# Mixer step schedule: gate-projection matmuls split into partial accumulations woven between the GLA and sample-state steps, with the later steps moved earlier

A Trainium2 kernel in raw Bass, reviewed for correctness before it was run.

## The reference

~~~python
import functools
import jax, jax.numpy as jnp
from jax import lax
import numpy as np
D_MODEL = 1024
BATCH = 1
SEQ = 512
DEPTH = 2
DEC_BATCH = 8
DEC_SEQ = 4
PAST_LEN = 2048
PAGE_SIZE = 128
MIX_WIDTH = D_MODEL
HEAD_DIM = 64
GLA_HEADS = 4
GLA_DV = (MIX_WIDTH // 2) // GLA_HEADS
GLA_DK = GLA_DV // 2
GLA_QK_W = GLA_HEADS * GLA_DK
GLA_V_W = GLA_HEADS * GLA_DV
GATE_RANK = 16
GATE_NORM = 16.0
GLA_CHUNK = 64
SWA_HEADS = (MIX_WIDTH - GLA_V_W) // HEAD_DIM
SWA_KV_HEADS = 2
SWA_GROUP = SWA_HEADS // SWA_KV_HEADS
SWA_Q_W = SWA_HEADS * HEAD_DIM
SWA_KV_W = SWA_KV_HEADS * HEAD_DIM
WINDOW = 128
ROT_DIM = HEAD_DIM // 4
ROPE_THETA = 500000.0
D_FF = 2816
EPS = 1e-6
IN_SPLITS = (GLA_QK_W, GLA_QK_W, GLA_V_W, GLA_V_W, GATE_RANK, SWA_Q_W, SWA_KV_W, SWA_KV_W)
IN_WIDTH = 2 * GLA_QK_W + 2 * GLA_V_W + GATE_RANK + SWA_Q_W + 2 * SWA_KV_W
kernel_name = 'hymba_gla_swa_macaron_step'
def rmsnorm(x, g):
    xf = x.astype(jnp.float32)
    y = xf * lax.rsqrt(jnp.mean(xf * xf, axis=-1, keepdims=True) + EPS)
    return (y * g.astype(jnp.float32)).astype(x.dtype)
def swiglu(h, w_gu, w_down):
    gate, up = jnp.split(h @ w_gu, 2, axis=-1)
    return (jax.nn.silu(gate) * up) @ w_down
def rope_partial(x, pos):
    half = ROT_DIM // 2
    inv = jnp.power(jnp.float32(ROPE_THETA), -jnp.arange(half, dtype=jnp.float32) * (2.0 / ROT_DIM))
    ang = pos.astype(jnp.float32)[:, None] * inv[None, :]
    cos = jnp.cos(ang)[None, :, None, :].astype(x.dtype)
    sin = jnp.sin(ang)[None, :, None, :].astype(x.dtype)
    x1 = x[..., :half]
    x2 = x[..., half:ROT_DIM]
    return jnp.concatenate([x1 * cos - x2 * sin, x2 * cos + x1 * sin, x[..., ROT_DIM:]], axis=-1)
def gla_chunked(q, k, v, g, s0):
    B, L, H, _ = q.shape
    C = min(GLA_CHUNK, L)
    n = -(-L // C)
    pad = n * C - L
    def blocks(t):
        t = jnp.pad(t.astype(jnp.float32), ((0, 0), (0, pad), (0, 0), (0, 0)))
        return t.reshape(B, n, C, H, t.shape[-1]).transpose(1, 0, 3, 2, 4)
    causal = jnp.tril(jnp.ones((C, C), dtype=bool))
    def step(S, inp):
        qc, kc, vc, gc = inp
        b = jnp.cumsum(gc, axis=-2)
        b_last = b[..., -1:, :]
        qb = qc * jnp.exp(b)
        att = jnp.where(causal, jnp.einsum('bhid,bhjd->bhij', qb, kc * jnp.exp(-b)), 0.0)
        o = jnp.einsum('bhij,bhjv->bhiv', att, vc) + jnp.einsum('bhid,bhdv->bhiv', qb, S)
        S = jnp.exp(b_last[..., 0, :])[..., None] * S + jnp.einsum('bhjd,bhjv->bhdv', kc * jnp.exp(b_last - b), vc)
        return S, o
    S, o = lax.scan(step, s0.astype(jnp.float32), (blocks(q), blocks(k), blocks(v), blocks(g)))
    o = o.transpose(1, 0, 3, 2, 4).reshape(B, n * C, H, -1)[:, :L]
    return o, S
def sink_attention(q, k, v, q_pos, k_pos, sinks):
    B, N, Q = q.shape[:3]
    qg = q.reshape(B, N, Q, SWA_KV_HEADS, SWA_GROUP, HEAD_DIM)
    s = jnp.einsum('bnqhgd,bnkhd->bnhgqk', qg, k, preferred_element_type=jnp.float32) * (HEAD_DIM ** -0.5)
    qp = q_pos[:, :, None]
    kp = k_pos[:, None, :]
    mask = (kp <= qp) & (kp > qp - WINDOW) & (kp >= 0)
    s = jnp.where(mask[None, :, None, None], s, -jnp.inf)
    sink = sinks.astype(jnp.float32).reshape(SWA_KV_HEADS, SWA_GROUP)[:, :, None, None]
    m = jnp.maximum(jnp.max(s, axis=-1, keepdims=True), sink)
    p = jnp.exp(s - m)
    probs = p / (jnp.sum(p, axis=-1, keepdims=True) + jnp.exp(sink - m))
    o = jnp.einsum('bnhgqk,bnkhd->bnqhgd', probs.astype(v.dtype), v)
    return o.reshape(B, N * Q, SWA_HEADS * HEAD_DIM)
def swa_prompt(q, k, v, sinks):
    B, L = q.shape[:2]
    nb = L // WINDOW
    qb = q.reshape(B, nb, WINDOW, SWA_HEADS, HEAD_DIM)
    def ctx(t):
        tp = jnp.pad(t, ((0, 0), (WINDOW, 0), (0, 0), (0, 0))).reshape(B, nb + 1, WINDOW, SWA_KV_HEADS, HEAD_DIM)
        return jnp.concatenate([tp[:, :-1], tp[:, 1:]], axis=2)
    q_pos = jnp.arange(L).reshape(nb, WINDOW)
    k_pos = jnp.concatenate([q_pos - WINDOW, q_pos], axis=1)
    out = sink_attention(qb, ctx(k), ctx(v), q_pos, k_pos, sinks)
    wb = min(WINDOW, L)
    return out, k[:, L - wb:], v[:, L - wb:]
def swa_sample(q, k, v, sinks, *, k_buf, v_buf, pos):
    wb = k_buf.shape[1]
    k_all = jnp.concatenate([k_buf.astype(k.dtype), k], axis=1)
    v_all = jnp.concatenate([v_buf.astype(v.dtype), v], axis=1)
    k_pos = jnp.concatenate([PAST_LEN - wb + jnp.arange(wb), pos])[None]
    out = sink_attention(q[:, None], k_all[:, None], v_all[:, None], pos[None], k_pos, sinks)
    return out, k_all[:, -wb:], v_all[:, -wb:]
def layer(x, pos, gla_s0, swa_fn, p):
    (n1, ffn1_gu, ffn1_down, n_mix, w_in, w_a2, b_a, gla_g, sinks, swa_g, w_out, n2, ffn2_gu, ffn2_down) = p
    x = x + 0.5 * swiglu(rmsnorm(x, n1), ffn1_gu, ffn1_down)
    h = rmsnorm(x, n_mix)
    B, L, _ = h.shape
    offs = np.cumsum(IN_SPLITS)[:-1].tolist()
    qg, kg, vg, rg, a_low, qs, ks, vs = jnp.split(h @ w_in, offs, axis=-1)
    def heads(t, nh):
        return t.reshape(B, L, nh, -1)
    log_a = jax.nn.log_sigmoid((a_low @ w_a2 + b_a).astype(jnp.float32)) / GATE_NORM
    o_g, s_new = gla_chunked(heads(qg, GLA_HEADS) * (GLA_DK ** -0.5), heads(kg, GLA_HEADS),
                             heads(vg, GLA_HEADS), heads(log_a, GLA_HEADS), gla_s0)
    o_g = o_g * lax.rsqrt(jnp.mean(o_g * o_g, axis=-1, keepdims=True) + EPS)
    o_g = (o_g.reshape(B, L, GLA_V_W) * gla_g.astype(jnp.float32)
           * jax.nn.silu(rg.astype(jnp.float32))).astype(x.dtype)
    qs = rope_partial(heads(qs, SWA_HEADS), pos)
    ks = rope_partial(heads(ks, SWA_KV_HEADS), pos)
    vs = heads(vs, SWA_KV_HEADS)
    o_s, k_keep, v_keep = swa_fn(qs, ks, vs, sinks)
    o_s = rmsnorm(o_s, swa_g)
    x = x + jnp.concatenate([o_g, o_s.astype(x.dtype)], axis=-1) @ w_out
    x = x + 0.5 * swiglu(rmsnorm(x, n2), ffn2_gu, ffn2_down)
    return x, s_new.astype(gla_s0.dtype), k_keep, v_keep
def setup_inputs(seed: int = 0) -> dict:
    key = jax.random.key(seed)
    ks = jax.random.split(key, 24)
    f32 = jnp.float32
    win_buf = min(WINDOW, PAST_LEN)
    def nrm(k, shape, scale):
        return jax.random.normal(k, shape, f32) * scale
    def gain(k, shape):
        return 1.0 + 0.02 * jax.random.normal(k, shape, f32)
    return {
        'x_prompt': nrm(ks[0], (BATCH, SEQ, D_MODEL), 1.0),
        'x_sample': nrm(ks[1], (DEC_BATCH, DEC_SEQ, D_MODEL), 1.0),
        'state_gla': nrm(ks[2], (DEPTH, DEC_BATCH, GLA_HEADS, GLA_DK, GLA_DV), 0.5),
        'cache_swa_k': nrm(ks[3], (DEPTH, DEC_BATCH, win_buf, SWA_KV_HEADS, HEAD_DIM), 1.0),
        'cache_swa_v': nrm(ks[4], (DEPTH, DEC_BATCH, win_buf, SWA_KV_HEADS, HEAD_DIM), 1.0),
        'norm_ffn1': gain(ks[5], (DEPTH, D_MODEL)),
        'w_ffn1_gu': nrm(ks[6], (DEPTH, D_MODEL, 2 * D_FF), D_MODEL ** -0.5),
        'w_ffn1_down': nrm(ks[7], (DEPTH, D_FF, D_MODEL), D_FF ** -0.5),
        'norm_mix': gain(ks[8], (DEPTH, D_MODEL)),
        'w_in': nrm(ks[9], (DEPTH, D_MODEL, IN_WIDTH), D_MODEL ** -0.5),
        'w_gate_up': nrm(ks[10], (DEPTH, GATE_RANK, GLA_QK_W), GATE_RANK ** -0.5),
        'b_gate': nrm(ks[11], (DEPTH, GLA_QK_W), 0.1),
        'gla_norm': gain(ks[12], (DEPTH, GLA_V_W)),
        'attn_sinks': nrm(ks[13], (DEPTH, SWA_HEADS), 0.5),
        'swa_norm': gain(ks[14], (DEPTH, SWA_Q_W)),
        'w_out': nrm(ks[15], (DEPTH, MIX_WIDTH, D_MODEL), MIX_WIDTH ** -0.5),
        'norm_ffn2': gain(ks[16], (DEPTH, D_MODEL)),
        'w_ffn2_gu': nrm(ks[17], (DEPTH, D_MODEL, 2 * D_FF), D_MODEL ** -0.5),
        'w_ffn2_down': nrm(ks[18], (DEPTH, D_FF, D_MODEL), D_FF ** -0.5),
        'norm_final': gain(ks[19], (D_MODEL,)),
    }
def reference(x_prompt, x_sample, state_gla, cache_swa_k, cache_swa_v,
              norm_ffn1, w_ffn1_gu, w_ffn1_down, norm_mix, w_in, w_gate_up, b_gate,
              gla_norm, attn_sinks, swa_norm, w_out, norm_ffn2, w_ffn2_gu, w_ffn2_down,
              norm_final):
    def params(l):
        return (norm_ffn1[l], w_ffn1_gu[l], w_ffn1_down[l], norm_mix[l], w_in[l], w_gate_up[l],
                b_gate[l], gla_norm[l], attn_sinks[l], swa_norm[l], w_out[l], norm_ffn2[l],
                w_ffn2_gu[l], w_ffn2_down[l])
    pos_p = jnp.arange(SEQ)
    s0_p = jnp.zeros((BATCH, GLA_HEADS, GLA_DK, GLA_DV), state_gla.dtype)
    xp = x_prompt
    gla_p, k_p, v_p = [], [], []
    for l in range(DEPTH):
        xp, s, kk, vv = layer(xp, pos_p, s0_p, swa_prompt, params(l))
        gla_p.append(s)
        k_p.append(kk)
        v_p.append(vv)
    pos_s = PAST_LEN + jnp.arange(DEC_SEQ)
    xs = x_sample
    gla_s, k_s, v_s = [], [], []
    for l in range(DEPTH):
        swa_fn = functools.partial(swa_sample, k_buf=cache_swa_k[l], v_buf=cache_swa_v[l], pos=pos_s)
        xs, s, kk, vv = layer(xs, pos_s, state_gla[l], swa_fn, params(l))
        gla_s.append(s)
        k_s.append(kk)
        v_s.append(vv)
    y_prompt = rmsnorm(xp, norm_final)
    y_sample = rmsnorm(xs, norm_final)
    return (y_prompt, y_sample, jnp.stack(gla_p), jnp.stack(k_p), jnp.stack(v_p),
            jnp.stack(gla_s), jnp.stack(k_s), jnp.stack(v_s))
_drawn_inputs = setup_inputs
def setup_inputs(seed=0):
    import zlib
    import numpy as np
    out = dict(_drawn_inputs(seed))
    spreads = {}
    factors = {'norm_ffn1': 3.562,
     'gla_norm': 20.95,
     'attn_sinks': 4.601,
     'swa_norm': 12.931,
     'norm_ffn2': 6.334,
     'norm_final': 7.98}
    for name, (base, spread) in spreads.items():
        noise = np.random.default_rng([zlib.crc32(name.encode()), seed]).standard_normal(out[name].shape)
        drawn = base * np.exp(spread * noise) if base else spread * noise
        out[name] = __import__('jax').numpy.asarray(drawn.astype(out[name].dtype))
    for name, factor in factors.items():
        out[name] = (out[name] * factor).astype(out[name].dtype)
    return out
~~~

## The kernel before

This version passed the check below.

Parts that the change does not touch are left out, as marked.

~~~python
from contextlib import ExitStack
import numpy as np
import concourse.bass as bass
from concourse import mybir
F32 = mybir.dt.float32
F32R = mybir.dt.float32r
I32 = mybir.dt.int32
ALU = mybir.AluOpType
ACT = mybir.ActivationFunctionType
AX_X = mybir.AxisListType.X
P = 128
D = 1024
DEPTH = 2
SEQ = 512
NB = 8
NT = 4
SAMP = NB * NT
T = SEQ + SAMP
TH = T // 2
KT = D // P
D_FF = 2816
FT = D_FF // P
WIN = 128
HD = 64
PAST = 2048
EPS = 1e-6
CHUNK = 64
NCHK = SEQ // CHUNK
NBLK = SEQ // WIN
GH = 4
DN_CH = -(-FT // KT)
CH_GU = 2 * FT
CH_FFN = CH_GU + KT * DN_CH
RING = 4
RAW = 2
IN_TILES = ["kS", "vS", "qS0", "qS1", "qS2", "qS3", "a", "kG0", "kG1", "qG0", "qG1",
            "vG0", "vG1", "vG2", "vG3", "rG0", "rG1", "rG2", "rG3"]
CH_IN = len(IN_TILES) + 1
CH_MIX = CH_IN + KT
CH_LAYER = 2 * CH_FFN + CH_MIX
CH_ALL = DEPTH * CH_LAYER
PLAIN = 3
NPAIR = 4
PHASE = FT // 2
N1 = PHASE - PLAIN
ND = KT // 2
GU2 = N1 + ND
NU = GU2 + PHASE + ND
NGU = N1 + PHASE
NPL = 2 * PLAIN
KH = KT // 2
WB = KH * P
PB = PLAIN * P
PL_GU = 2 * PLAIN
PL_MIX = PL_GU
PL_H1 = PL_MIX + CH_MIX
PL_LAYER = PL_H1 + PL_GU
assert PL_LAYER % RING == 0 and PL_H1 % RAW == 0 and PL_GU % RAW == 0 and PHASE == PLAIN + 2 * NPAIR and NU % 2
OPS = ["A11", "S1", "S2", "A12", "S4", "S3", "A22"]
SUMS = ["S1", "S3", "S2", "S4"]
POOL_LOW = ["A11", "A12", "S4", "S3", "A22"]
RHS = ["B11", "B21", "B22", "T2", "T3", "T4", "T1"]
PRODUCTS = {"A11": ("B11", 0, True), "S1": ("T1", 2, True), "S2": ("T2", 1, True), "A12": ("B21", 0, False),
            "S4": ("B22", 2, False), "S3": ("T3", 1, False), "A22": ("T4", 0, True)}
SETS = [PRODUCTS[op][0] for op in OPS]
B_ORDER = ["n11", "n12", "n13", "n14", "T1", "n21", "n22", "n23", "n24", "T2", "T3", "T4"]
SLAB = {"B11": 0, "B12": 1, "T1": 2, "B21": 3, "B22": 4, "T3": 5, "T2": 0, "T4": 1}
GU_PAIR = [2, 0, 1, 0, 1, 2]
HIGH_ORDER = ["B11", "T1", "B21", "B22", "T2", "T3", "T4"]
DVE_SETS = ["B11", "T2", "T3", "T4"]
POOL_SETS = ["T1", "B21", "B22"]
PIECES = [(0, P), (P, P), (TH, P), (TH + P, P), (2 * P, TH - 2 * P), (TH + 2 * P, TH - 2 * P)]
JOBS = ["kS", "vS", "qS0", "qS1", "qS2", "qS3", "a", "kG0", "z0", "kG1", "z1", "qG0", "qG1",
        "vG0", "vG1", "vG2", "vG3", "rG0", "rG1", "rG2", "squares", "rG3"] + [f"out{n}" for n in range(KT)]
UNITS = [(b, jj) for jj in range(2) for b in range(NBLK)]
def in_chunk(name):
    c = 0
    for n in IN_TILES:
        if n == name:
            return c
        c += 2 if n == "a" else 1
    raise KeyError(name)
def job_pair(i):
    return 2 if i == 0 else 0 if i == 2 else i % 2
def is_down(s):
    return N1 <= s < GU2 or s >= GU2 + PHASE
def tile_of(s):
    return PLAIN + s if s < N1 else PHASE + s - GU2
def place_of(f):
    g = f % PHASE
    if g < PLAIN:
        return "plain", g
    return ("left", "right")[(g - PLAIN) % 2], (g - PLAIN) // 2
def mixer_steps():
    n = len(UNITS)
    slot = {1: [("rope", 0)],
            2: [("vstr", 0), ("rope", 1), ("scan", 0)],
            3: [("rope", 2)],
            4: [("rope", 3)],
            6: [("rope", 4)],
            7: [("samp_q", 0)],
            10: [("gatef", 0), ("gatef", 1)],
            11: [("gate", 0)],
            12: [("decay", 0)],
            13: [("vtr", 0), ("keys", 0), ("gate", 1)],
            14: [("vtr", 1), ("decay", 1), ("samp_s", 0), ("nrm", n)],
            15: [("vtr", 2), ("keys", 1), ("samp_t", 0), ("kltr", 0), ("load_s0", 0)],
            16: [("samp_o", 0), ("store_kv", 0), ("kltr", 1), ("kltr", 2), ("vtr", 3),
                 ("vtr", 4), ("gs_att", 0)],
            17: [("gs_o", 0), ("att", 0), ("kv", 0), ("kv", 1)] + [("ssq", j) for j in range(4)],
            18: [("att", 1), ("o", 0), ("kv", 2), ("kv", 3), ("gs_kv", 0), ("gs_kv", 1), ("s_add", 0)],
            19: [("att", 2), ("o", 1), ("kv", 4), ("kv", 5), ("gs_kv", 2), ("gs_kv", 3)],
            20: [("s_norm", 0), ("smix", 0), ("smix", 1)],
            21: [("att", 3), ("smix", 2), ("o", 2), ("kv", 6), ("kv", 7), ("smix", 3)] +
                [("silu", j) for j in range(4)] + [("gs_kv", 4)],
            22: [("o", 3)] + [("gsq", h) for h in range(GH)] + [("gs_kv", 5), ("gs_kv", 6)],
            23: [("gss", 0), ("gs_kv", 7), ("store", 0)],
            24: [("gbc", 0), ("gbc", 1), ("gmix", 0)],
            25: [("gmix", 1), ("gbc", 2)],
            26: [("gbc", 3), ("gmix", 2)],
            27: [("gmix", 3)]}
    unit_slots = [4, 5, 6, 7, 9, 11, 12, 13, 14, 15]
    steps = [("load", 0)]
    for i, name in enumerate(JOBS):
        steps.append(("in", i))
        if i == 0:
            steps.append(("norm", 0))
        if name != "squares":
            steps.append(("evac", i))
        mine = slot.get(i, [])
        if i in unit_slots:
            u = unit_slots.index(i)
            steps += [("pv", u - 2)] * (0 <= u - 2 < n)
            steps += [x for x in mine if x[0] == "vtr"]
            steps += [("score", u)] * (0 <= u < n)
            steps += [("ptr", u - 1)] * (0 <= u - 1 < n)
            steps += [x for x in mine if x[0] in ("rope", "samp_q", "gate", "decay", "keys")]
            steps += [("nrm", u)] * (0 <= u < n)
            mine = [x for x in mine if x not in steps]
        steps += mine
    return steps
def trunk(nc, xT, stream, gains, lparams, wa2, cos_t, sin_t, swa_mask, samp_mask, gla_mask,
          glas_mask, bmask, ident_d, s0_d, kc_d, vc_d, y_d, s_p_d, kv_p_d, s_s_d, k_s_d, v_s_d):
    U = T * 4
    base = -(-nc.sbuf_base // 64) * 64
    plan = {"at": base}
    def sb(name, shape, dt=F32, at=None):
        size = int(np.prod(shape[1:])) * 4
        if at is None:
            at = plan["at"]
            plan["at"] += -(-size // 64) * 64
        return nc.alloc_sbuf_tensor_at(name, list(shape), dt, offset=at)
    ctx = ExitStack()
    with ctx:
        big = plan["at"]
        plan["at"] += 4 * 7 * 2 * TH * 4 + FT * 2 * U
        rhs = [sb("rhs0", [P, KH, 2, 7, TH], F32R, at=big + 34 * U), sb("rhs1", [P, KH, 2, 7, TH], F32R, at=big)]
# ... lines 158 to 160 left out
        h_end = sb("h_end", [P, 2, KT, T], F32R, at=big)
        h_mid = sb("h_mid", [P, 2, KT, T], F32R, at=big + 46 * U)
        hs = [h_end, h_mid]
        b_tmp = [sb("b_tmp0", [P, 6, KH, TH], at=big + 16 * U), sb("b_tmp1", [P, 6, KH, TH], at=big + 34 * U)]
        s_tmp0 = sb("s_tmp00", [P, 2, WB], at=big + 62 * U)
# ... lines 166 to 173 left out
        w_raw = sb("w_raw", [P, RAW, KT * P])
        w_hi = sb("w_hi", [P, RING, KT * P], F32R)
        w_lo = sb("w_lo", [P, RING, KT * P], F32R)
        s_tmp = []
        for half in range(2):
            last = (2 * ((half * PL_H1 + PL_GU) % RING) + len(OPS)) % (2 * RING) * WB * 4
            s_tmp.append([sb(f"s_tmp{half}{i}", [P, WB], at=plan["at"] - (2 - i) * RING * KT * P * 4 + last)
                          for i in range(2)])
        pl_raw = sb("pl_raw", [P, PB], at=plan["at"])
# ... lines 183 to 193 left out
        eps = sb("eps", [P, 1])
        rt = sb("rt", [P, 5 * GH])
        g_first = sb("g_first", [P, KT])
        ebl = sb("ebl", [P, 2, 16])
# ... lines 198 to 252 left out
        ps = ctx.enter_context(nc.psum_tensor("ps", [P, 8, 512], F32))
        def pair(i):
            return ps[:, 2 * i:2 * i + 2, 0:TH]
        def halves(ap):
# ... lines 257 to 300 left out
        def sq_tile(j):
            return (g_buf, sq_buf)[j // 2][:, j % 2, :]
        def go_out():
            return ps[:, 6, 0:4 * SAMP].rearrange("p (h b g t) -> p h b g t", h=2, b=NB, g=2)
        def mixed(k):
            hi, lo = (mixS_hi, mixS_lo) if k < 4 else (mixG_hi, mixG_lo)
            return hi[:, k % 4, :], lo[:, k % 4, :]
        def sem(name):
            return ctx.enter_context(nc.semaphore(name))
# ... lines 310 to 388 left out
        STEPS = mixer_steps()
        def earlier(pos, step):
            return sum(x[0] == step for x in STEPS[:pos])
        B_STEPS = 2 * KT - 2
        N_LOADS = 9
# ... lines 394 to 414 left out
        def _(sp):
            def whole(l, p, c):
                n = l * PL_LAYER + p
                if n >= RAW:
                    sp.wait_ge(lo_ready, n + 1 - RAW)
                sp.dma_start(w_raw[:, p % RAW, :], stream[l * CH_LAYER + c]).then_inc(raw_loaded[p % RAW], 16)
            def block(l, half, s, name):
# ... lines 422 to 430 left out
            def unit_blocks(l, half, s):
                n = unit(l, half, s)
                if s == 0:
                    ch = l * PL_LAYER + half * PL_H1 + PL_GU
                    sp.wait_ge(lo_ready, ch - 1)
                    block(l, half, s, "A11")
                    block(l, half, s, "A12")
                    sp.wait_ge(lo_ready, ch)
                    block(l, half, s, "A22")
                    block(l, half, s, "A21")
# ... lines 441 to 489 left out
        def _(pool):
            pool.memset(ones[:, :], 1.0).then_inc(ones_set, 1)
            def low(l, p):
                pool.wait_ge(hi_ready, l * PL_LAYER + p + 1)
                pool.tensor_tensor(w_lo[:, p % RING, :], w_raw[:, p % RAW, :], w_hi[:, p % RING, :].bitcast(F32),
                                   ALU.subtract).then_inc(lo_ready, 1)
            def op_low(l, half, s, op):
                j = OPS.index(op)
# ... lines 498 to 593 left out
        def _(pe):
            def product(dst, slot, col, rhs_hi, rhs_lo, first, last):
                cols = slice(col, col + P)
                for w, r in ((w_hi, rhs_hi), (w_lo, rhs_hi), (w_hi, rhs_lo)):
# ... lines 598 to 601 left out
                return ins
            def model_tile(dst, chunk, slot, h, stage=None, middle=None):
                pe.wait_ge(lo_ready, chunk + 1)
                for k in range(KT):
                    if stage is not None and k >= 5:
# ... lines 607 to 719 left out
                        plain_product(s, 1, 1, 1)
            def ffn_half(l, half):
                ch = l * PL_LAYER + half * PL_H1
                fb = plains(l, half, 0)
                gb = (2 * l + half) * PLAIN
                stage = l * 3 + half * 2
                pe.wait_ge(*h_tile(stage, 4))
                for q in range(PL_GU):
                    if q == 3:
                        pe.wait_ge(act_ready, fb + 1)
                    elif q == 4:
                        pe.wait_ge(gate_scaled, gb + 2)
                    model_tile(pair(GU_PAIR[q]), ch + q, (half * PL_H1 + q) % RING, hs[half],
                               stage if q == 0 else None, stage if q == 1 else None).then_inc(chunk_done, 1)
                    if q == 0:
                        norm_sum(stage)
                for s in range(NU):
                    window(l, half, s)
            def output_half(ch, half, n, dst):
                c = CH_IN + half * 4 + n // 2
                pe.wait_ge(lo_ready, ch + (c + 1))
                slot = (PL_MIX + c) % RING
                for k in range(4):
                    if n == 0:
                        pe.wait_ge(m["mix_ready"], half * 4 + k + 1)
                    ins = product(dst, slot, (n % 2 * 4 + k) * P, *mixed(half * 4 + k),
                                  k == 0, k == 3)
                ins.then_inc(chunk_done if n % 2 else m["in_done"], 1)
            def square_sum(dst, squares):
                for hf in range(2):
                    ins = pe.matmul(dst[:, hf, :], ones[:, :], squares[:, hf * TH:(hf + 1) * TH],
                                    start=True, stop=True)
                return ins
            def mixer(l):
                ch = l * PL_LAYER + PL_MIX
                stage = l * 3 + 1
                for pos, (step, i) in enumerate(STEPS):
                    if step == "in":
                        name = JOBS[i]
                        if i == 0:
                            pe.wait_ge(*h_tile(stage, 4))
                        if i >= 3:
                            pe.wait_ge(m["in_used"], i - 1)
                        dst = pair(job_pair(i))
                        if name == "squares":
                            pe.wait_ge(m["s_added"], 1)
                            ins = square_sum(dst, sq_tile(0))
                            ins.then_inc(m["ssum_done"], 1)
                            continue
                        if name[:3] == "out":
                            output_half(ch, 0, int(name[3]), dst)
                            continue
                        if name[0] == "z":
                            pr = int(name[1])
                            pe.wait_ge(m["loaded"], 16 * N_LOADS)
                            pe.wait_ge(m["in_used"], JOBS.index("a") + 1)
                            for hf in range(2):
                                ins = pe.matmul(dst[:, hf, :], wa[0:16, pr * P:(pr + 1) * P],
                                                aT[0:16, hf * TH:(hf + 1) * TH], start=True, stop=True)
                            ins.then_inc(m["in_done"], 1)
                            continue
                        c = in_chunk(name)
                        if name == "a":
                            for part in range(2):
                                pe.wait_ge(lo_ready, ch + (c + part + 1))
                                for k in range(4 * part, 4 * part + 4):
                                    ins = product(dst, (PL_MIX + c + part) % RING, (k % 4) * P, h_mid[:, 0, k, :],
                                                  h_mid[:, 1, k, :], k == 0, k == KT - 1)
                                if part == 0:
                                    ins.then_inc(chunk_done, 1)
                        else:
                            ins = model_tile(dst, ch + c, (PL_MIX + c) % RING, h_mid,
                                             stage if i == 0 else None, stage if i == 1 else None)
                        ins.then_inc(chunk_done, 1)
                    elif step == "norm":
                        norm_sum(stage)
                    elif step == "vstr":
                        pe.wait_ge(m["in_used"], 2)
                        pe.wait_ge(rs_copied, l * 3 + 2)
                        for tb in range(5):
                            w = P if tb < 4 else SAMP
                            dst = ps[0:w, 6, tb * P:(tb + 1) * P] if tb < 4 else ps[0:w, 7, 0:P]
                            ins = pe.transpose(dst, vS[:, tb * P:tb * P + w], ident[:, :])
                        ins.then_inc(m["vst_done"], 1)
                    elif step == "score":
                        b, jj = UNITS[i]
                        pe.wait_ge(m["roped"], 2 * jj + 3)
                        if i >= 1:
                            pe.wait_ge(m["masked"], i)
                        k0 = max(b - 1, 0) * WIN
                        o = 0 if b else WIN
                        for g in range(2):
                            rows = slice(g * HD, (g + 1) * HD)
                            for uu in range(2):
                                ins = pe.matmul(ps[:, 4 + g, uu * 256 + o:(uu + 1) * 256],
                                                qS[rows, 2 * jj + uu, b * WIN:(b + 1) * WIN],
                                                kS[rows, k0:(b + 1) * WIN], start=True, stop=True)
                        ins.then_inc(m["score_done"], 1)
                    elif step == "ptr":
# ... lines 819 to 822 left out
                        else:
                            pe.wait_ge(m["vst_out"], 2)
                        if earlier(pos, "vtr"):
                            pe.wait_ge(m["v_out"], earlier(pos, "vtr"))
                        for a in range(4):
                            for kb in range(0 if b else 1, 2):
# ... lines 829 to 856 left out
                    elif step == "samp_t":
# ... lines 858 to 865 left out
                        ins.then_inc(m["st_done"], 1)
                    elif step == "samp_o":
                        pe.wait_ge(m["st_out"], 2)
                        pe.wait_ge(m["v_out"], earlier(pos, "vtr"))
                        pe.matmul(ps[:, 7, 0:2 * P], vs_tok[0:SAMP, 4, :], p_t[0:SAMP, 2 * P:4 * P],
                                  start=True, stop=False)
# ... lines 872 to 890 left out
                    elif step == "vtr":
                        if i < 3:
                            pe.wait_ge(m["pt_out"], earlier(pos, "ptr"))
                            if i:
                                pe.wait_ge(m["v_out"], i)
# ... lines 896 to 899 left out
                        if i < 4:
                            pe.wait_ge(m["in_used"], JOBS.index(f"vG{i}") + 1)
                            for tb in range(4):
                                ins = pe.transpose(ps[:, 6 if i == 3 else 7, tb * P:(tb + 1) * P],
                                                   vG[:, i, tb * P:(tb + 1) * P], ident[:, :])
                        else:
                            for h in range(GH):
                                ins = pe.transpose(ps[0:SAMP, 7, h * P:(h + 1) * P], vG[:, h, SEQ:T],
                                                   ident[:, :])
                        ins.then_inc(m["vtr_done"], 1)
                    elif step == "kv":
                        pe.wait_ge(m["att_out"], i // 2 + 1)
                        rows = slice((i % 2) * CHUNK, (i % 2 + 1) * CHUNK)
                        for h in range(GH):
                            pr, hh = divmod(h, 2)
                            ins = pe.matmul(ps[hh * HD:(hh + 1) * HD, 4 + i % 2, pr * P:(pr + 1) * P],
                                            klT[rows, i // 2, h * HD:(h + 1) * HD],
                                            v_tok[rows, i // 2, h * P:(h + 1) * P], start=True, stop=True)
                        ins.then_inc(m["kv_done"], 1)
                    elif step == "att":
                        if i == 0:
                            pe.wait_ge(m["ga_out"], 1)
                        else:
                            pe.wait_ge(m["state_made"], 2 * i)
                        for h in range(GH):
                            pr, hh = divmod(h, 2)
                            rows = slice(hh * HD, (hh + 1) * HD)
# ... lines 927 to 929 left out
                    elif step == "o":
                        pe.wait_ge(m["att_out"], i + 1)
                        pe.wait_ge(m["state_made"], 2 * i + 1)
                        if i == 0:
                            pe.wait_ge(m["go_out"], 1)
                        else:
                            pe.wait_ge(m["o_out"], i)
                        if earlier(pos, "gs_kv"):
                            pe.wait_ge(m["gkv_used"], earlier(pos, "gs_kv"))
                        for h in range(GH):
                            pr, hh = divmod(h, 2)
                            at, bank = pr * P, 6 + hh
                            pe.matmul(ps[:, bank, at:at + P], v_tok[:, i, h * P:(h + 1) * P],
                                      attm[:, i % 2, hh, pr, :], start=True, stop=False)
                            for c in (2 * i, 2 * i + 1):
                                if c == 0:
                                    continue
                                o = at + (c % 2) * CHUNK
                                ins = pe.matmul(ps[:, bank, o:o + CHUNK],
                                                s_ring[hh * HD:(hh + 1) * HD, c % 4, pr, :],
                                                qG[hh * HD:(hh + 1) * HD, pr, c * CHUNK:(c + 1) * CHUNK],
                                                start=False, stop=c == 2 * i + 1)
                        ins.then_inc(m["o_done"], 1)
                    elif step == "gs_att":
                        pe.wait_ge(m["kb_made"], 2)
                        pe.wait_ge(m["kl_out"], 3)
                        for h in range(GH):
                            pr, hh = divmod(h, 2)
                            rows = slice(hh * HD, (hh + 1) * HD)
                            ins = pe.matmul(ps[0:SAMP, 4 + hh, pr * SAMP:(pr + 1) * SAMP], kG[rows, pr, SEQ:T],
                                            qG[rows, pr, SEQ:T], start=True, stop=True)
                        ins.then_inc(m["ga_done"], 1)
                    elif step == "gs_o":
                        pe.wait_ge(m["ga_out"], 1)
                        pe.wait_ge(m["s0_loaded"], 16)
                        pe.wait_ge(m["v_out"], 5)
                        pe.wait_ge(m["q_paired"], 1)
                        for h in range(GH):
                            pr, hh = divmod(h, 2)
                            pe.matmul(go_out()[:, pr, :, hh, :], v_tok[0:SAMP, 4, h * P:(h + 1) * P],
                                      atts[0:SAMP, hh, pr, :].rearrange("p (b t) -> p b t", t=NT),
                                      start=h == 0, stop=False)
                        for pr in range(2):
                            for b in range(NB):
                                ins = pe.matmul(go_out()[:, pr, b, :, :], s0[:, b, pr, :], qd[:, pr, b, :, :],
                                                start=False, stop=pr == 1 and b == NB - 1)
                        ins.then_inc(m["go_done"], 1)
                    elif step == "gs_kv":
                        pe.wait_ge(m["klm_made"], i + 1)
                        pe.wait_ge(m["o_out"], earlier(pos, "o"))
                        if i >= 2:
                            pe.wait_ge(m["gkv_used"], i - 1)
                        for h in range(GH):
                            pr, hh = divmod(h, 2)
                            ins = pe.matmul(ps[hh * HD:(hh + 1) * HD, 6 + i % 2, pr * P:(pr + 1) * P],
                                            klm[0:SAMP, i % 2, h * HD:(h + 1) * HD],
                                            v_tok[0:SAMP, 4, h * P:(h + 1) * P], start=True, stop=True)
                        ins.then_inc(m["gkv_done"], 1)
                    elif step == "gss":
                        pe.wait_ge(m["gsq"], GH)
                        pe.wait_ge(m["att_out"], NBLK)
                        pe.wait_ge(m["state_made"], NCHK)
                        for h in range(GH):
                            for tb in range(5):
                                w = P if tb < 4 else SAMP
                                c = h * 4 + tb if tb < 4 else 16 + h
                                ins = pe.matmul(ps[0:w, 4, c:c + 1], sq_tile(h)[:, tb * P:tb * P + w],
                                                ones[:, 0:1], start=True, stop=True)
                        ins.then_inc(m["gss_done"], 1)
                    elif step == "gbc":
                        pe.wait_ge(m["g_recip"], 2)
                        if i == 1:
                            pe.wait_ge(m["gkv_used"], NB)
                            pe.wait_ge(m["o_out"], NBLK)
                        elif i >= 2:
                            pe.wait_ge(m["mix_made"], 4 + i - 1)
                        for tb in range(5):
                            w, c = (P, 4 * i + tb) if tb < 4 else (SAMP, 16 + i)
                            ins = pe.matmul(ps[:, 4 + 2 * (i % 2) + tb // 4, (tb % 4) * P:(tb % 4) * P + w],
                                            rt[0:w, c:c + 1].to_broadcast([w, P]), ident[0:w, 0:w],
                                            start=True, stop=True)
                        ins.then_inc(m["gbc_done"], 1)
                pe.wait_ge(m["gkv_used"], NB)
                for n in range(KT):
                    if n == 2:
                        pe.wait_ge(m["in_used"], len(JOBS))
                    if n >= 4:
                        pe.wait_ge(*h_tile(l * 3 + 2, n - 4))
                    output_half(ch, 1, n, pair((n + 2) % 4))
            pe.wait_ge(ones_set, 1)
            pe.wait_ge(start_loaded, 32)
# ... lines 1021 to 1027 left out
        def _(act):
            def high_part(l, p, freed=None):
                act.wait_ge(raw_loaded[p % RAW], l * (PL_LAYER // RAW * 16) + (p // RAW + 1) * 16)
                if freed is None:
                    act.wait_ge(chunk_done, l * PL_LAYER + p + 1 - RING)
                else:
                    act.wait_ge(prod_done, freed)
                act.activation(w_hi[:, p % RING, :], w_raw[:, p % RAW, :], ACT.Copy).then_inc(hi_ready, 1)
            def square(l, n):
                act.wait_ge(x_ready, x_count(l, n))
                act.activation(h_mid[:, 0, n, :], pair((n + 2) % 4), ACT.Copy,
                               scale=lp[:, LG + KT + n:LG + KT + n + 1])
                if n >= 3:
                    act.wait_ge(sq_added, (l * 3 + 1) * (KT - 2) + n - 2)
                dst = ssum[:, :] if n == 0 else sq_buf[:, n % 2, :]
                act.activation(halves(dst), pair((n + 2) % 4), ACT.Square).then_inc(sq_made, 1)
                act.activation(halves(x[:, n, :]), pair((n + 2) % 4), ACT.Copy).then_inc(x_kept, 1)
            def out_part(l, half, s, i):
                t, hf, at = ((0, 0, 0), (0, 1, 2), (1, 0, 0), (1, 1, 1))[i]
# ... lines 1047 to 1053 left out
                if n >= 3:
                    act.wait_ge(sq_added, (l * 3 + p) * (KT - 2) + n - 2)
                dst = ssum[:, part] if n == 0 else d_sq[half][:, n % 2, part]
                act.activation(dst, src, ACT.Square).then_inc(part_sq, 1)
                if not is_final(l, half):
                    act.activation(x[:, n, part], src, ACT.Copy).then_inc(part_kept, 1)
# ... lines 1060 to 1065 left out
            def rs_copy(phase):
                act.wait_ge(rs_spread, phase + 1)
                act.activation(halves(rs[:, :]), pair(3), ACT.Copy).then_inc(rs_copied, 1)
            def unit_high(l, half, s, op):
                n = unit(l, half, s)
# ... lines 1071 to 1073 left out
                else:
                    act.wait_ge(chunk_done, l * PL_LAYER + half * PL_H1 + PL_GU - RING + j // 2 + 1)
                if op[0] == "S":
                    done = {"S1": "S2", "S2": "S4"}.get(op, op)
# ... lines 1078 to 1226 left out
            def mixer(l):
# ... lines 1228 to 1233 left out
                for pos, (step, i) in enumerate(STEPS):
# ... lines 1235 to 1290 left out
                    elif step == "gatef":
                        z = (t1, shuf)[i]
                        act.wait_ge(m["in_used"], JOBS.index(f"z{i}") + 1)
                        log = (t2, t4)[i]
                        link(act.activation(log[:, :], z[:, :], ACT.Abs))
# ... lines 1296 to 1330 left out
                    elif step == "silu":
                        act.wait_ge(m["in_used"], JOBS.index(f"rG{i}") + 1)
                        act.activation(rG[:, i, :], rG[:, i, :], ACT.Silu).then_inc(m["r_silu"], 1)
                    elif step == "ssq":
                        act.wait_ge(m["so_out"], 1)
                        act.activation(sq_tile(i), qS[:, i, :], ACT.Square).then_inc(m["ssq"], 1)
                    elif step == "s_norm":
                        act.wait_ge(m["ssum_done"], 1)
# ... lines 1339 to 1351 left out
                    elif step == "o":
                        act.wait_ge(m["o_done"], i + 1)
                        for hh in range(2):
                            ins = act.activation(
                                oG[:, hh:4:2, i * P:(i + 1) * P],
                                ps[:, 6 + hh, 0:256].rearrange("p (h n) -> p h n", h=2),
                                ACT.Copy)
                        ins.then_inc(m["o_out"], 1)
                    elif step == "gs_o":
                        act.wait_ge(m["go_done"], 1)
                        for hh in range(2):
                            ins = act.activation(oG[:, hh:4:2, SEQ:T].rearrange("p h (b t) -> p h b t", t=NT),
                                                 go_out()[:, :, :, hh, :], ACT.Copy)
                        ins.then_inc(m["go_out"], 1)
                    elif step == "store_kv":
                        act.wait_ge(m["roped"], 1)
# ... lines 1368 to 1374 left out
                    elif step == "gsq":
                        act.wait_ge(m["o_out"], NBLK)
                        act.wait_ge(m["go_out"], 1)
                        act.wait_ge(m["mix_made"], 4)
                        act.activation(sq_tile(i), oG[:, i, :], ACT.Square).then_inc(m["gsq"], 1)
                for n in range(KT):
                    square(l, n)
# ... lines 1382 to 1391 left out
            for n in range(KT):
# ... lines 1393 to 1399 left out
                act.wait_ge(x_loaded[n], 16)
                act.activation(dst, x[:, n, :], ACT.Square).then_inc(sq_ready, 1)
            act.wait_ge(eps_set, 1)
            for l in range(DEPTH):
# ... lines 1404 to 1413 left out
        def _(dve):
# ... lines 1415 to 1723 left out
            def mixer(l):
# ... lines 1725 to 1758 left out
                for pos, (step, i) in enumerate(STEPS):
# ... lines 1760 to 1770 left out
                    elif step == "evac":
                        name = JOBS[i]
                        src = pair(job_pair(i))
                        if name[:3] == "out":
                            n = int(name[3])
                            out_done(0, n)
                            dve.tensor_tensor(halves(x[:, n, :]), src, halves(x[:, n, :]),
                                              ALU.add).then_inc(m["in_used"], 1)
                            continue
                        if name[0] == "z":
                            pr = int(name[1])
                            dve.wait_ge(m["in_done"], pr + 1)
                            dve.tensor_scalar(halves((t1, shuf)[pr][:, :]), src, lp[:, BG + pr:BG + pr + 1],
                                              None, ALU.add).then_inc(m["in_used"], 1)
                            continue
                        c = in_chunk(name) + (1 if name == "a" else 0)
# ... lines 1787 to 1793 left out
                        dve.tensor_tensor(halves(dst), src, halves(rs[:, :]), ALU.mult)\
                           .then_inc(m["in_used"], 1)
                    elif step == "rope":
                        t = kS[:, :] if i == 0 else qS[:, i - 1, :]
                        dve.wait_ge(m["loaded"], 16 * N_LOADS)
                        dve.wait_ge(m["in_used"], (1, 3, 4, 5, 6)[i])
                        link(dve.stream_shuffle(shuf[:, :], t, rope_swap()))
                        link(dve.tensor_tensor(shuf[:, :], shuf[:, :], sin_s[:, :], ALU.mult))
# ... lines 1802 to 1938 left out
                    elif step == "s_add":
                        dve.wait_ge(m["ssq"], 4)
                        for j in range(1, 3):
                            link(dve.tensor_tensor(sq_tile(0), sq_tile(0), sq_tile(j), ALU.add))
                        dve.tensor_tensor(sq_tile(0), sq_tile(0), sq_tile(3), ALU.add).then_inc(m["s_added"], 1)
                    elif step == "s_norm":
                        dve.wait_ge(m["s_root"], 1)
                        dve.reciprocal(sq_tile(0), sq_tile(0)).then_inc(m["in_used"], 1)
                        dve.wait_ge(m["in_used"], JOBS.index("squares") + 1)
                    elif step == "smix":
                        dve.scalar_tensor_tensor(out=qS[:, i, :], in0=qS[:, i, :],
# ... lines 1950 to 1955 left out
                    elif step == "gmix":
# ... lines 1957 to 1967 left out
                        if i == GH - 1:
                            low_part(7, a_buf[:, i % 2, :])
                dve.wait_ge(m["in_used"], len(JOBS))
                def evacuate(n):
                    out_done(1, n)
# ... lines 1973 to 1993 left out
            for n in range(KT):
                g = LG + 2 * KT + n
                dve.scalar_tensor_tensor(out=halves(x[:, n, :]), in0=halves(x[:, n, :]), scalar=lp[:, g:g + 1],
                                         in1=pair(3), op0=ALU.mult, op1=ALU.mult).then_inc(y_ready, 1)
def constants():
    half = HD // 8
    inv = np.power(np.float32(500000.0), -np.arange(half, dtype=np.float32) * np.float32(2.0 / (2 * half)))
    pos = np.concatenate([np.arange(SEQ), np.tile(PAST + np.arange(NT), NB)]).astype(np.float32)
# ... lines 2002 to 2016 left out
def weight_stream(w):
    out = np.zeros((CH_ALL, P, KT * P), np.float32)
    def gate_up(a):
        return a.reshape(KT, P, 2, FT, P).transpose(3, 2, 1, 0, 4).reshape(CH_GU, P, KT * P)
    def down(a, dst):
        a = a.reshape(FT, P, KT, P).transpose(2, 1, 0, 3)
        for d in range(2 * ND):
# ... lines 2024 to 2059 left out
def kernel(**inputs):
# ... lines 2061 to 2094 left out
    aps = {k: nc.dram_tensor(k, v.shape, mybir.dt.from_np(v.dtype), kind="ExternalInput").ap()
           for k, v in arrays.items()}
    aps |= {k: nc.dram_tensor(k, v, F32, kind="ExternalOutput").ap() for k, v in outs.items()}
# ... lines 2098 to 2110 left out
~~~

## The change

The change keeps the tensor engine busy while the short GLA steps wait on the vector and scalar engines. Six of the eight k-products of rG0, rG1, rG2 and rG3 are issued early, as "pre" steps between the dependent small matmuls, and the "in" step then finishes k = 6 and 7 in the same PSUM pair. The GLA, sample-state and normalisation steps are packed into earlier slots. The first two sample-state products now run before the first "o" step and wait for the evacuation of the sample output instead.

~~~diff
--- before.py
+++ after.py
@@ -104,22 +104,23 @@
             12: [("decay", 0)],
             13: [("vtr", 0), ("keys", 0), ("gate", 1)],
             14: [("vtr", 1), ("decay", 1), ("samp_s", 0), ("nrm", n)],
             15: [("vtr", 2), ("keys", 1), ("samp_t", 0), ("kltr", 0), ("load_s0", 0)],
-            16: [("samp_o", 0), ("store_kv", 0), ("kltr", 1), ("kltr", 2), ("vtr", 3),
-                 ("vtr", 4), ("gs_att", 0)],
-            17: [("gs_o", 0), ("att", 0), ("kv", 0), ("kv", 1)] + [("ssq", j) for j in range(4)],
-            18: [("att", 1), ("o", 0), ("kv", 2), ("kv", 3), ("gs_kv", 0), ("gs_kv", 1), ("s_add", 0)],
-            19: [("att", 2), ("o", 1), ("kv", 4), ("kv", 5), ("gs_kv", 2), ("gs_kv", 3)],
-            20: [("s_norm", 0), ("smix", 0), ("smix", 1)],
-            21: [("att", 3), ("smix", 2), ("o", 2), ("kv", 6), ("kv", 7), ("smix", 3)] +
-                [("silu", j) for j in range(4)] + [("gs_kv", 4)],
-            22: [("o", 3)] + [("gsq", h) for h in range(GH)] + [("gs_kv", 5), ("gs_kv", 6)],
-            23: [("gss", 0), ("gs_kv", 7), ("store", 0)],
-            24: [("gbc", 0), ("gbc", 1), ("gmix", 0)],
-            25: [("gmix", 1), ("gbc", 2)],
-            26: [("gbc", 3), ("gmix", 2)],
-            27: [("gmix", 3)]}
+            16: [("samp_o", 0), ("store_kv", 0), ("pre", (17, 0, 2)), ("kltr", 1), ("kltr", 2), ("vtr", 3),
+                 ("pre", (17, 2, 4)), ("vtr", 4), ("gs_att", 0), ("pre", (17, 4, 6)), ("gs_o", 0), ("att", 0)],
+            17: [("kv", 0), ("kv", 1)] + [("ssq", j) for j in range(4)] +
+                [("pre", (18, 0, 2)), ("gs_kv", 0), ("gs_kv", 1), ("att", 1), ("pre", (18, 2, 4)), ("o", 0),
+                 ("kv", 2), ("kv", 3), ("pre", (18, 4, 6)), ("gs_kv", 2), ("gs_kv", 3), ("att", 2)],
+            18: [("o", 1), ("kv", 4), ("kv", 5), ("pre", (19, 0, 2)), ("gs_kv", 4), ("gs_kv", 5), ("att", 3),
+                 ("s_add", 0), ("pre", (19, 2, 4)), ("o", 2), ("kv", 6), ("kv", 7), ("pre", (19, 4, 6)),
+                 ("gs_kv", 6), ("gs_kv", 7)],
+            20: [("s_norm", 0), ("pre", (21, 0, 2)), ("smix", 0), ("o", 3), ("smix", 1), ("pre", (21, 2, 4)),
+                 ("smix", 2), ("store", 0)] + [("gsq", h) for h in range(GH)] + [("smix", 3), ("pre", (21, 4, 6))],
+            21: [("gss", 0)] + [("silu", j) for j in range(4)],
+            22: [("gbc", 0), ("gbc", 1), ("gmix", 0)],
+            23: [("gmix", 1), ("gbc", 2)],
+            24: [("gbc", 3), ("gmix", 2)],
+            25: [("gmix", 3)]}
     unit_slots = [4, 5, 6, 7, 9, 11, 12, 13, 14, 15]
     steps = [("load", 0)]
     for i, name in enumerate(JOBS):
         steps.append(("in", i))
@@ -752,10 +753,21 @@
                 return ins
             def mixer(l):
                 ch = l * PL_LAYER + PL_MIX
                 stage = l * 3 + 1
+                begun = {}
                 for pos, (step, i) in enumerate(STEPS):
-                    if step == "in":
+                    if step == "pre":
+                        i, k0, k1 = i
+                        c = in_chunk(JOBS[i])
+                        if k0 == 0:
+                            pe.wait_ge(m["in_used"], i - 1)
+                            pe.wait_ge(lo_ready, ch + c + 1)
+                        for k in range(k0, k1):
+                            product(pair(job_pair(i)), (PL_MIX + c) % RING, k * P, h_mid[:, 0, k, :], h_mid[:, 1, k, :],
+                                    k == 0, False)
+                        begun[i] = k1
+                    elif step == "in":
                         name = JOBS[i]
                         if i == 0:
                             pe.wait_ge(*h_tile(stage, 4))
                         if i >= 3:
@@ -778,9 +790,13 @@
                                                 aT[0:16, hf * TH:(hf + 1) * TH], start=True, stop=True)
                             ins.then_inc(m["in_done"], 1)
                             continue
                         c = in_chunk(name)
-                        if name == "a":
+                        if i in begun:
+                            for k in range(begun[i], KT):
+                                ins = product(dst, (PL_MIX + c) % RING, k * P, h_mid[:, 0, k, :], h_mid[:, 1, k, :],
+                                              False, k == KT - 1)
+                        elif name == "a":
                             for part in range(2):
                                 pe.wait_ge(lo_ready, ch + (c + part + 1))
                                 for k in range(4 * part, 4 * part + 4):
                                     ins = product(dst, (PL_MIX + c + part) % RING, (k % 4) * P, h_mid[:, 0, k, :],
@@ -975,9 +991,12 @@
                                                 start=False, stop=pr == 1 and b == NB - 1)
                         ins.then_inc(m["go_done"], 1)
                     elif step == "gs_kv":
                         pe.wait_ge(m["klm_made"], i + 1)
-                        pe.wait_ge(m["o_out"], earlier(pos, "o"))
+                        if earlier(pos, "o"):
+                            pe.wait_ge(m["o_out"], earlier(pos, "o"))
+                        else:
+                            pe.wait_ge(m["go_out"], 1)
                         if i >= 2:
                             pe.wait_ge(m["gkv_used"], i - 1)
                         for h in range(GH):
                             pr, hh = divmod(h, 2)
~~~

## The check

The check is the build for the chip, then a run in the instruction-level simulator with its race detector on. The run must end, and the outputs must be finite and agree with the reference within bounds. The ways it can end:

A. it passes
B. a data race: two accesses to the same memory (SBUF, PSUM or DRAM) that nothing orders, a PSUM bank conflict among them
C. a semaphore race: a wait that different increments can meet, or an increment or clear that is not ordered with a wait and can change what the wait sees
D. deadlock or hang: instructions wait on each other for ever, whether the build finds the cycle, the simulator stops, or the run times out
E. NaN or inf turns up in an output or on the way
F. wrong values: finite, but they differ from the reference by more than the check allows
G. a read of memory that was never written or still holds another tile's data, or an access out of bounds
H. the build refuses the kernel: no space, an operand or instruction that the hardware rules do not allow, or a check of the builder such as low-precision accumulation
I. the chip stops the program with an error

## The review, before the run

**PSUM pairs under "pre".** `job_pair` gives jobs 17, 19 and 21 pair 1 (banks 2 and 3), and job 18 pair 0 (banks 0 and 1).
- Each first "pre" waits `in_used >= i - 1`.
- Job 17 waits for 16, so job 15 is evacuated. Job 18 waits for 17 (job 16), job 19 for 18 (job 17), and job 21 for 20 (job 19).
- These are the last users of each pair. DVE alone increments `in_used`, in order, so the wait cannot be met early.
- Squares (job 20) uses pair 0 while job 21 is open in pair 1. out0 still waits for 21, which is the reciprocal after ACT's square root.

**Open accumulation groups.** Only k = 0 passes `first`, and only k = 7 passes `last`. The attention, kv, o, gs_kv and transpose steps use banks 4 to 7. No start flag can clear bits in banks 0 to 3 between the parts. `begun[i]` is 6, so the "in" step adds k = 6 and 7 with `first` False. Each k is used once and the order of summation is unchanged.

**Weights.** "pre" waits `lo_ready >= ch + c + 1`, the same value as `model_tile`. `chunk_done` is still raised once, on the final product. The ring slot is not freed early, and DVE's evacuation sees the complete sum.

**Banks 6 and 7.**
- gs_o writes bank 6 columns 0 to 127, and ACT copies them out under `go_out`. gs_kv 0 (bank 6) now waits for `go_out`.
- gs_kv 1 (bank 7) follows gs_o, which waited `v_out >= 5`, so the last transpose has left bank 7.
- o 0 waits `gkv_used >= 2`, o 1 for 4, o 2 for 6, o 3 for 8.
- gs_kv 2 and 3 wait `o_out >= 1`, 4 and 5 for 2, 6 and 7 for 3. gs_kv i >= 2 also waits `gkv_used >= i - 1`.
- Reader and writer alternate correctly throughout.

**Banks 4 and 5, and the rings.** The relative order of att, kv and o is unchanged: att0, kv0-1, att1, o0, kv2-3, att2, o1, kv4-5, att3, o2, kv6-7, o3. `attm[i % 2]` and `s_ring[c % 4]` are therefore reused in the proven order. For example, kv 5 replaces state 2 only after o 1.

**Shared square tiles.** gsq now precedes smix 3 in ACT's order and waits `mix_made >= 4`. The gbc waits show that `mix_made` counts vector work. DVE's smix 3 shows no wait for ACT before its multiply. It can count to 4 while ACT waits, after which ACT makes the last high part. sq_tile(0) is not overwritten before its last reader.

**Cycles.**
- In slot 17, o 0 needs gs_kv 0 and 1 consumed, and both precede it everywhere.
- In slot 18, gs_kv 6 needs ACT's o 2, which comes earlier.
- In slot 20, squares needs s_add from slot 18. gsq needs o 3, which is earlier on PE.
- gss in slot 21 needs four gsq. silu 3 needs evacuation 21, which precedes it.
- "store" follows gs_kv 7 and kv 7.

**Tail.** The second output half writes banks 4 and 5 after only `mix_ready` 5. However, "in" 29 waited `in_used >= 28`, and DVE passes gmix 2 (slot 24) before evacuating job 27.

**Other engines.** "pre" carries a tuple. The visible handlers compare `step` first and ignore unknown names. Shapes, dtypes and SBUF allocation do not change.

**Least trusted place.** The weight prefetch in the ACT step loop and on Pool is not shown. pre 18 in slot 17 needs the low part of chunk 17 before gs_kv 0. If Pool made it only at "in" 18, and also built klm 2 in slot 17, the two would wait on each other. A ring of four slots whose refill waits for `p + 1 - RING` implies preparation several chunks ahead, so this is unlikely. A hidden alias of `klm`, now written earlier, is the second doubt.

Chances: A 0.85, B 0.05, C 0.01, D 0.05, E 0.005, F 0.015, G 0.01, H 0.01, I 0.

Forecast: A

## The result

The version passed the check. It also gave the right result on a Trainium2 chip.

## An earlier try

An earlier version of this change failed with a data race:

~~~text
PsumBankConflict: PSUM bank conflict (core 0): PE WRITE(ps) and the earlier Activation READ(ps) both use PSUM bank 6, partitions 0-31, and nothing orders them: the earlier instruction is Activation instruction #579 and engine PE is only synchronized with Activation instructions through #577. Two engines may not access one 2048-byte PSUM bank within the same 32-partition quadrant at the same time, reads included and whether or not their bytes overlap (here partitions 0-127 on Activation and 0-63 on PE): the bank is one single-ported RAM per partition and the hardware does not arbitrate. On trn2 the NEFF runs to completion and NRT reports TRAINIUM_NC_ERROR_TYPE_PSUM_COLLISION (NRT_EXEC_COMPLETED_WITH_ERR, code 1004), a colliding read can return corrupted data and a colliding Activation or DVE write is mostly dropped; measured for every pairing of a PE write, an Activation read or write and a DVE read or write in one block, clean across quadrants and across banks. Order the two with a semaphore wait, or put them on different banks. (neuron-cc's scheduler fences such pairs, in a pass concourse does not run; Tile serializes the accesses to each PSUM bank.)
[cut]
~~~

From that version to this one:

~~~diff
--- before.py
+++ after.py
@@ -986,19 +986,22 @@
                                       atts[0:SAMP, hh, pr, :].rearrange("p (b t) -> p b t", t=NT),
                                       start=h == 0, stop=False)
                         for pr in range(2):
                             for b in range(NB):
                                 ins = pe.matmul(go_out()[:, pr, b, :, :], s0[:, b, pr, :], qd[:, pr, b, :, :],
                                                 start=False, stop=pr == 1 and b == NB - 1)
                         ins.then_inc(m["go_done"], 1)
                     elif step == "gs_kv":
                         pe.wait_ge(m["klm_made"], i + 1)
-                        pe.wait_ge(m["o_out"], earlier(pos, "o"))
+                        if earlier(pos, "o"):
+                            pe.wait_ge(m["o_out"], earlier(pos, "o"))
+                        else:
+                            pe.wait_ge(m["go_out"], 1)
                         if i >= 2:
                             pe.wait_ge(m["gkv_used"], i - 1)
                         for h in range(GH):
                             pr, hh = divmod(h, 2)
                             ins = pe.matmul(ps[hh * HD:(hh + 1) * HD, 6 + i % 2, pr * P:(pr + 1) * P],
                                             klm[0:SAMP, i % 2, h * HD:(h + 1) * HD],
                                             v_tok[0:SAMP, 4, h * P:(h + 1) * P], start=True, stop=True)
                         ins.then_inc(m["gkv_done"], 1)
                     elif step == "gss":
~~~

## Which parts matter

Each of these was run through the same check:

- the change without its part at lines 108 to 121 (from `16: [("samp_o", 0), ("store_kv", 0), ("kltr", 1), ("kltr", 2), ("vtr",`) of the kernel before: passed the check
- the change without its part at lines 979 to 979 (from `pe.wait_ge(m["o_out"], earlier(pos, "o"))`) of the kernel before: failed with a data race ("PsumBankConflict: PSUM bank conflict (core 0): PE WRITE(ps) and the earlier Activation READ(ps) both use PSUM bank 6, partitions 0-31, and nothing orders them: the earlier instruction is Activation instruction #579 and engine PE is only synchronized with Activation instructions through #577. Two engines may not access one 2048-byte PSUM bank within the same 32-partition quadrant at the same time, reads included and whether or not their bytes overlap (here partitions 0-127 on Activation and 0-63 on PE): the bank is one single-ported RAM per partition and ")

## Why

**What decided it: bank 6 between gs_o and gs_kv 0.** Three runs isolate this place.
- The new schedule with the old wait `pe.wait_ge(m["o_out"], earlier(pos, "o"))` fails. It reports a PE write and an earlier Activation read of bank 6 with nothing ordering them.
- The new schedule with the conditional wait passes.
- The old schedule with the rest of the change kept also passes. There gs_kv 0 follows o 0, so the `else` branch is never taken.

**Why the old line stopped working.** In the kernel before, slot 18 listed `("att", 1), ("o", 0), ("kv", 2), ("kv", 3), ("gs_kv", 0)`. At gs_kv 0, `earlier(pos, "o")` was 1. The wait on `o_out` also covered the sample output indirectly, because PE's o 0 runs `pe.wait_ge(m["go_out"], 1)` first.

The new slot 17 puts gs_kv 0 and gs_kv 1 before o 0. `earlier(pos, "o")` is then 0, and waiting for a count of at least 0 orders nothing. The wait for `go_out` was never written in the gs_kv step; it was inherited from o 0.

The accesses fit the message. `go_out()` is `ps[:, 6, 0:4 * SAMP]`, read by ACT on all 128 partitions. gs_kv 0 has `6 + i % 2` = 6, and its h = 0 matmul writes rows 0 to 63. The columns overlap too: 0 to 127 read, 0 to 127 written for pr = 0.

**Why the new line works.** ACT raises `go_out` on the second of its two copies out of bank 6. `pe.wait_ge(m["go_out"], 1)` in the `else` branch therefore puts both reads before the PE write. gs_kv 1 (bank 7) takes the same branch, after gs_o on PE.

**Later gs_kv against o.** Counting positions in the new schedule:
- o 0, 1, 2 and 3 wait `gkv_used` for 2, 4, 6 and 8.
- gs_kv 2–3, 4–5 and 6–7 wait `o_out` for 1, 2 and 3.

Each side waits for the evacuation of the other's last write to the bank. By the waits shown, dropping the `gkv_used` wait before o 0 would leave its banks unordered against the reading of gs_kv 0 and 1 (not run).

**Split accumulation.** "pre" passes `k == 0, False` and the finishing part passes `False, k == KT - 1`. One first and one last product bound the eight k-products. Work issued between the parts goes to banks 4 to 7 wherever its output is shown (the outputs of att and kltr are in lines left out), while jobs 17, 19 and 21 use pair 1 and job 18 uses pair 0. The Trainium skill's page on PSUM says a group's first matmul clears the written bits of its own bank and quadrants only, so the open sums survive. Starting again at k = 6 would discard the first six products (not run).

**Buffers of the split.** The first part waits `pe.wait_ge(m["in_used"], i - 1)`, which covers the evacuation of job i − 2, the last user of the pair for jobs 17, 18, 19 and 21. `chunk_done` is raised only by the final product. If a "pre" step raised it, ACT could refill the weight slot while products were still to come (not run).

**gsq before smix 3.** ACT's gsq waits `mix_made` for 4 before overwriting the square tiles. The passing run shows that this ends and that the race detector finds nothing there.

**Not settled.** No run removed the "pre" handler's waits one by one, so which of them are strictly needed is open. The refill order of the weights lies in lines left out; the passing run shows only that it suffices.

## On a chip

The version also gave the right result on a Trainium2 chip. The Trainium skill's page on PSUM says colliding accesses are not arbitrated and can return wrong data, so one correct chip run supports the ordering but does not replace the count of waits.

## The review in hindsight

The forecast of A was right. The step that decided it was under "Banks 6 and 7": "gs_kv 0 (bank 6) now waits for `go_out`", followed by the alternating counts for o and gs_kv. The earlier try and the run with that part left out confirm that this wait is needed.

The review states the new wait but does not say why the old one failed: `earlier(pos, "o")` becomes 0 in the new slot 17, and the old cover came through o 0's own `go_out` wait. Saying so would have shown that the branch is essential.

One statement is loose though harmless: "Squares (job 20) uses pair 0 while job 21 is open in pair 1." In `mixer_steps`, `("in", 20)` is appended before slot 20's `("pre", (21, 0, 2))`, so PE issues squares before job 21 opens; what may overlap job 21 is the reading of its result in pair 0.

The "least trusted place" was the weight prefetch, with a hidden alias of `klm` as second doubt; the run closed both.

## What to carry to other kernels

When steps are reordered, recompute every wait whose target is counted from the schedule. A target that drops to 0 waits for nothing. Then ask which other accesses the old wait covered indirectly, through a wait inside the step it used to follow, and write that wait explicitly. For PSUM, check this per bank and quadrant, with reads counted as well as writes.
